# A change to a kernel

A Trainium2 kernel in raw Bass. Each change is traced through the code before it is run; then its result is given, and at the end why.

## The inputs

From the reference program:

~~~python
D_MODEL = 1024
BATCH = 1
SEQ = 512
DEPTH = 1
D_MIX = D_MODEL
HEAD_DIM = 64
D_ATTN = D_MIX // 2
N_HEADS = D_ATTN // HEAD_DIM
D_CONV = D_MIX - D_ATTN
D_IN = 3 * D_ATTN + 2 * D_CONV
CONV_WIDTH = 31
DILATED_BRANCHES = ((128, 1), (512, 4), (2048, 16))
ATTN_BLOCK = 128
N_GROUPS = 4
EXPERTS_PER_GROUP = 8
N_EXPERTS = N_GROUPS * EXPERTS_PER_GROUP
TOP_K_INNER = 2
D_EXPERT = D_MODEL // 2
MOE_BLOCK = 256
NORM_EPS = 1e-6
N_MOD = 6
CHUNK = 64
Q_BLOCK = 128
N_META = 16
SB_HEADS = 8
SB_HEAD_DIM = 64
GLA_HEADS = 4
GLA_HEAD_DK = 128
GLA_HEAD_DV = 256
GATE_RANK = 16
GATE_TAU = 16.0
D_FF = 2816
CONV_W = 3
N_BRANCHES = 2
EPS = 1e-6
SB_WIDTH = SB_HEADS * SB_HEAD_DIM
GLA_K_WIDTH = GLA_HEADS * GLA_HEAD_DK
GLA_V_WIDTH = GLA_HEADS * GLA_HEAD_DV
IN_WIDTHS = (SB_WIDTH, SB_WIDTH, SB_WIDTH, GLA_K_WIDTH, GLA_K_WIDTH, GLA_V_WIDTH, GLA_V_WIDTH, GATE_RANK, N_BRANCHES * D_MODEL)
_drawn_inputs = setup_inputs
def setup_inputs(seed=0):
    out = dict(first_inputs(seed))
    for name, value in second_inputs(seed + 1).items():
        if name != "x":
            out[name + "_2"] = value
    return out
def setup_inputs(seed=0):
    import zlib
    import numpy as np
    out = dict(_drawn_inputs(seed))
    spreads = {}
    factors = {'b_mod': 2.709,
     'g_norm1': 5.246,
     'conv_b': 8.0,
     'conv_ln_g': 7.401,
     'conv_ln_b': 7.242,
     'g_norm2': 3.135,
     'b_router_group': 8.0,
     'b_router_expert': 7.546,
     'gla_head_norm_2': 4.907,
     'norm_mix_post_2': 3.483,
     'norm_ffn_pre_2': 3.2,
     'conv_b_2': 5.098,
     'norm_ffn_post_2': 4.93}
    for name, (base, spread) in spreads.items():
        noise = np.random.default_rng([zlib.crc32(name.encode()), seed]).standard_normal(out[name].shape)
        drawn = base * np.exp(spread * noise) if base else spread * noise
        out[name] = __import__('jax').numpy.asarray(drawn.astype(out[name].dtype))
    for name, factor in factors.items():
        out[name] = (out[name] * factor).astype(out[name].dtype)
    return out
~~~

## The kernel

This version passes the check below. Parts that the changes do not touch are left out, as marked.

~~~python
import math
from contextlib import ExitStack
import concourse.bass as bass
from concourse import mybir
ALU = mybir.AluOpType
ACT = mybir.ActivationFunctionType
F32 = mybir.dt.float32
I32 = mybir.dt.int32
F32R = mybir.dt.float32r
U32 = mybir.dt.uint32
AX_X = mybir.AxisListType.X
P = 128
D = 1024
KT = D // P
SEQ = 512
TT = SEQ // P
META = 16
L2 = SEQ + META
HALF = L2 // 2
# ... lines 20 to 25 left out
CM = 512 // P
SLOPES = [2.0 ** (-8.0 * (h + 1) / HEADS) for h in range(HEADS)]
GROUPS, PER_GROUP, EXPERTS, FE = 4, 8, 32, 512
BR = 64
# ... lines 30 to 35 left out
GH, DK, DV = 4, 128, 256
LEVELS = 7
FF = 2816
FM = FF // P
# ... lines 40 to 48 left out
def columns_chunk(w, c0, width=512):
# ... lines 50 to 53 left out
def build_program(nc, a, out):
    ctx = ExitStack()
    with ctx:
        fixed = 24070
        fixed_mem = ctx.enter_context(nc.sbuf_tensor("fixed", [P, fixed], F32))
        psum = ctx.enter_context(nc.psum_tensor("psum", [P, 8, 512], F32))
# ... lines 60 to 71 left out
        before = region(P)
# ... lines 73 to 78 left out
        res = region(TT * D).rearrange("p (t n) -> p t n", t=TT)
# ... lines 80 to 102 left out
        with nc.sbuf_tensor("first_block_memory", [P, 14576], F32) as arena:
            g["arena"] = arena
            with nc.sbuf_tensor("token_parts1", [P, 2, KT, SEQ], F32R) as hTP:
# ... lines 106 to 108 left out
            with nc.sbuf_tensor("attention_memory", [P, 16400], F32) as late:
# ... lines 110 to 124 left out
        with nc.sbuf_tensor("linear_memory", [P, 14410], F32) as arena:
# ... lines 126 to 131 left out
        g["xP"] = ctx.enter_context(nc.sbuf_tensor("mix_parts", [P, 2, KT, L2], F32R))[:, :, :, :]
        g["arena"] = ctx.enter_context(nc.sbuf_tensor("mix_memory", [P, 5960], F32))
# ... lines 134 to 137 left out
def col(g, name):
    at = 0
# ... lines 140 to 164 left out
class Mods:
    def __init__(self, g, arrived, column_arrived):
        at = RAW_SLOTS * RAW
        flat = g["ring"].rearrange("p s n -> p (s n)")
        self.slots = [flat[:, at + i * CHUNK:at + (i + 1) * CHUNK] for i in range(MOD_SLOTS)]
        self.rows = [flat[:, at + i * 2048:at + (i + 1) * 2048] for i in range(COLUMN_SLOTS)]
        self.w, self.arrived, self.column_arrived, self.read = g["a"]["w_mod"][0], arrived, column_arrived, {}
    def load_rows(self, sp, k):
        sp.dma_start(self.rows[k % COLUMN_SLOTS], self.w[k * P:(k + 1) * P, 0:2048]).then_inc(
# ... lines 174 to 188 left out
def mod_step(g, dve, step, w, chunk, k):
    acc = g["modacc"][:, 512 * chunk:512 * chunk + 512]
    step(dve.scalar_tensor_tensor(out=acc, in0=w[:, k, :], scalar=g["csil"][:, k:k + 1], in1=acc,
                                  op0=ALU.mult, op1=ALU.add))
# ... lines 193 to 205 left out
def input_projection(g):
    nc, a, psum, arena = g["nc"], g["a"], g["psum"], g["arena"]
    mods, parts, small, hTP, res = g["mods"], g["parts1"], g["small"], g["hTP"], g["res"]
# ... lines 209 to 217 left out
    squares = arena[:, 10240:10240 + D]
# ... lines 219 to 232 left out
    ss, rstd = small[:, 8:12], small[:, 12:16]
# ... lines 234 to 240 left out
    with ExitStack() as cx:
# ... lines 242 to 277 left out
        def _(pe):
# ... lines 279 to 295 left out
            for rows, n, at in ((rows1, N1, 0), (rows2, N2, N1), (rows3, N3, N1 + N2)):
                pe.transpose(psum[:, COLS_BANK, at:at + n], rows[0:n, :], ident[0:n, 0:n]).then_inc(cols_ps, 1)
# ... lines 298 to 337 left out
        def _(act):
            def normed_row(k):
# ... lines 340 to 343 left out
                act.activation(hTP[:, 0, k, :], psum[:, 4 + k % 4, :], ACT.Identity, bias=modc[:, k:k + 1],
                               scale=A[:, k:k + 1]).then_inc(h_high, 1)
            def take(n):
# ... lines 347 to 352 left out
                elif n < 12:
                    act.activation(qT[:, m, :], src, ACT.Copy, scale=HD ** -0.5).then_inc(taken, 1)
# ... lines 355 to 371 left out
            act.dma_start(rows3[0:3 * FM, :], a["conv_w_2"][0].rearrange("j (m p) -> (j m) p", p=P)).then_inc(params, 16)
# ... lines 373 to 377 left out
            for t in range(TT):
                if t:
                    act.wait_ge(ssq, t)
                act.activation(squares, res[:, t, :], ACT.Square, accum_out=ss[:, t:t + 1]).then_inc(ssq, 1)
            act.wait_ge(var, 1)
            act.activation(rstd, rstd, ACT.Sqrt).then_inc(root, 1)
# ... lines 384 to 404 left out
        def _(dve):
# ... lines 406 to 424 left out
            dve.tensor_scalar(rstd, ss, 1.0 / D, EPS, ALU.mult, ALU.add).then_inc(var, 1)
            dve.wait_ge(root, 1)
            step(dve.reciprocal(rstd, rstd))
            for t in range(TT):
                dve.tensor_scalar(xn[:, t, :], res[:, t, :], rstd[:, t:t + 1], None, ALU.mult).then_inc(normed, 1)
# ... lines 430 to 468 left out
        def _(sp):
            sp.dma_start(res, a["x"][0].rearrange("(t p) n -> p t n", p=P)).then_inc(x_in, 16)
# ... lines 471 to 501 left out
        last = pe.transpose(g["psum"][:, 4 + k % 4, t * P:(t + 1) * P], g["xn"][:, t, k * P:(k + 1) * P], g["ident"])
    return last
def idle_products(g, pe, bank, count):
    for _ in range(count):
        pe.matmul(g["psum"][:, bank, :], g["ident"], g["constants"], start=True, stop=True)
def zero_stores(g, sp):
    table = g["dram"]["y"].rearrange("(b p) n -> p b n", p=P)
    per = BLOCKS * BR // P // ZERO_STORES
    def until(n):
        for i in range(g["zero_issued"][0], n):
            sp.dma_start(table[:, i * per:(i + 1) * per, :], g["meta"].unsqueeze(1).to_broadcast([P, per, D])).then_inc(
# ... lines 513 to 515 left out
def attention_and_conv(g):
    nc, a, psum, arena = g["nc"], g["a"], g["psum"], g["arena"]
# ... lines 518 to 529 left out
    squares = flat[:, 10240:12288].rearrange("p (m n) -> p m n", m=CM)
# ... lines 531 to 538 left out
    with ExitStack() as cx:
# ... lines 540 to 546 left out
        mean_ps, cent, sq, var_ps = sem("mean_in_psum"), sem("centred"), sem("squared"), sem("variance_in_psum")
# ... lines 548 to 550 left out
        def _(pe):
# ... lines 552 to 599 left out
            def spread():
                for m in range(CM):
                    pe.wait_ge(sq, m + 1)
# ... lines 603 to 636 left out
        def _(act):
# ... lines 638 to 664 left out
            for s in range(STEPS + 2):
# ... lines 666 to 672 left out
                if s == CONV_END + 2:
                    for m in range(CM):
                        act.wait_ge(cent, m + 1)
                        act.activation(squares[:, m, :], y[:, m, :], ACT.Square).then_inc(sq, 1)
# ... lines 677 to 748 left out
def output_and_routing(g, sem, dma_sem):
    nc, a, psum, late, dram = g["nc"], g["a"], g["psum"], g["late"], g["dram"]
    mixA, y, modacc, res = g["mixA"], g["y"], g["modacc"], g["res"]
    ident, ones, small = g["ident"], g["ones"], g["small"]
    gt1, sh2, sc2 = (modacc[:, o:o + D] for o in (2048, 3072, 4096))
    g2, squares = modacc[:, 0:D], modacc[:, D:2 * D]
# ... lines 755 to 757 left out
    tmp = late[:, 2064:3088].rearrange("p (i n) -> p i n", i=2)
    variance, deviation = late[:, 3088:3600], late[:, 3600:4112]
    EXPERTS_AT = 2 * GROUPS
    RL = EXPERTS_AT + EXPERTS
    ss, rstd, eps_col = small[:, 8:12], small[:, 12:16], small[:, 56:57]
# ... lines 763 to 786 left out
    both, earlier, where = tiles(EXPERTS), tiles(EXPERTS), tiles(EXPERTS)
# ... lines 788 to 813 left out
    def route_sync(sp):
        sp.dma_start(g2, a["g_norm2"].to_broadcast([P, D])).then_inc(loads, 16)
# ... lines 816 to 821 left out
        for i, (sem, count) in enumerate(((ready, 2 * TT - 1), (ready, 2 * TT), (h2s, 2 * TT), (h2_low, TT), (r_ps, TT)), 2):
            sp.wait_ge(sem, count)
            if sem is h2_low:
# ... lines 825 to 834 left out
    def route_pe(pe):
# ... lines 836 to 884 left out
        rows = lambda x: x.rearrange("p t n -> p (t n)")
# ... lines 886 to 893 left out
    def route_act(act):
        act.wait_ge(vr, 1)
        act.activation(deviation, variance, ACT.Sqrt).then_inc(rt, 1)
        for m in range(CM):
            act.wait_ge(z_ok, m + 1)
            act.activation(y[:, m, :], y[:, m, :], ACT.Silu, bias=col(g, "conv_ln_b")[:, m:m + 1],
                           scale=col(g, "conv_ln_g")[:, m:m + 1]).then_inc(conv_out, 1)
        act.wait_ge(eps_ok, 1)
        for t in range(TT):
            act.wait_ge(x1, 2 * t + 2)
            act.activation(squares, res[:, t, :], ACT.Square, accum_out=ss[:, t:t + 1]).then_inc(ssq, 1)
            act.wait_ge(ssq, t + 1)
            act.activation(rstd[:, t:t + 1], ss[:, t:t + 1], ACT.Sqrt, bias=eps_col, scale=1.0 / D).then_inc(root, 1)
# ... lines 907 to 917 left out
    def route_dve(dve, choose_first_rows):
        step = Steps(dve, dstep)
        def half_rows(t, n):
# ... lines 921 to 923 left out
            dve.tensor_tensor(tmp[:, n, :], psum[:, i % 4, :], gt1[:, cols], ALU.mult).then_inc(taken, 1)
            dve.wait_ge(taken, i + 1)
            dve.tensor_tensor(res[:, t, cols], res[:, t, cols], tmp[:, n, :], ALU.add).then_inc(x1, 1)
# ... lines 927 to 969 left out
        dve.tensor_scalar(variance, psum[:, 7, :], 1.0 / 512, EPS, ALU.mult, ALU.add).then_inc(vr, 1)
# ... lines 971 to 974 left out
        for h in range(2):
            rows = slice(BR * h, BR * h + BR)
            step(dve.tensor_copy(g["gt2"][rows, 0:512], modacc[rows, 5120 + 512 * h:5632 + 512 * h]))
        dve.wait_ge(loads, 16 * 5)
        step(dve.scalar_tensor_tensor(out=sc2.rearrange("p (k n) -> p k n", k=KT), in0=sc2.rearrange("p (k n) -> p k n", k=KT),
                                      scalar=1.0, in1=strided(g2, KT), op0=ALU.add, op1=ALU.mult))
# ... lines 981 to 1025 left out
        step(dve.scalar_tensor_tensor(out=counted, in0=is_twin, scalar=-float(BR), in1=counts, op0=ALU.mult, op1=ALU.add))
# ... lines 1027 to 1030 left out
        step(dve.scalar_tensor_tensor(out=spot, in0=is_spot, scalar=twin[:, 0:1], in1=spot, op0=ALU.mult, op1=ALU.subtract))
        step(dve.tensor_tensor(spot, spot, iota[:, 0:EXPERTS], ALU.add))
        step(dve.scalar_tensor_tensor(out=sent, in0=spot, scalar=TWIN + 0.5, in1=spot, op0=ALU.is_ge, op1=ALU.add))
        step(dve.tensor_tensor(sent, sent, is_twin, ALU.add))
        step(dve.scalar_tensor_tensor(out=shift, in0=sent, scalar=-float(BR), in1=ends[:, 0:EXPERTS], op0=ALU.mult, op1=ALU.add))
        step(dve.tensor_scalar(shift, shift, float((FIRST_MORE - 1) * BR), None, ALU.add))
        step(dve.scalar_tensor_tensor(out=where, in0=by_tile(is_twin), scalar=-float(BR), in1=ranks, op0=ALU.mult, op1=ALU.add))
        step(dve.scalar_tensor_tensor(out=over, in0=where, scalar=BR - 0.5, in1=by_tile(shift), op0=ALU.is_ge, op1=ALU.mult))
        step(dve.tensor_tensor(where, over, where, ALU.add))
        step(dve.scalar_tensor_tensor(out=where, in0=by_tile(sent), scalar=float(BR), in1=where, op0=ALU.mult, op1=ALU.add))
# ... lines 1041 to 1046 left out
        step(dve.scalar_tensor_tensor(out=counted, in0=is_twin, scalar=surplus[:, 0:1], in1=counts, op0=ALU.mult, op1=ALU.subtract))
        step(dve.scalar_tensor_tensor(out=counted, in0=is_spot, scalar=surplus[:, 0:1], in1=counted, op0=ALU.mult, op1=ALU.subtract))
# ... lines 1049 to 1065 left out
        step = Steps(dve, late_step)
# ... lines 1067 to 1092 left out
def load_expert(g, sp, i, e=None):
# ... lines 1094 to 1100 left out
def experts(g):
    nc, psum, dram, late, arena = g["nc"], g["psum"], g["dram"], g["late"], g["arena"]
# ... lines 1103 to 1129 left out
    with ExitStack() as cx:
# ... lines 1131 to 1208 left out
        def _(pe):
# ... lines 1210 to 1242 left out
            def down(b, slot, arrived):
                pe.wait_ge(ht_ok, b + 1)
                wait(pe, y_sb, b)
                pe.wait_ge(w_in[slot], arrived)
                w = slots[slot].rearrange("p (k n) -> p k n", k=4)
                for q in range(4):
                    for h in range(2):
                        last = pe.matmul(psum[half(h), BY, :], hT[:, q * BR:(q + 1) * BR], w[:, q, 512 * h:512 * h + 512],
                                         start=(q == 0), stop=(q == 3))
                last.then_inc(w_read, 1)
# ... lines 1253 to 1263 left out
            def more_rows(i):
# ... lines 1265 to 1272 left out
                down(b, *where[2])
# ... lines 1274 to 1292 left out
            for b in range(FIRST_MORE):
# ... lines 1294 to 1304 left out
                down(b, *where[2])
# ... lines 1306 to 1348 left out
        def _(dve):
# ... lines 1350 to 1373 left out
            def take_y(b):
                dve.wait_ge(w_read, b * 3 + 3)
                j, stored = stored_before(b)
                wait(dve, y_st[j], stored)
# ... lines 1378 to 1380 left out
            def choose_own():
                dve.wait_ge(routed, 1)
                at = iota[:, 0:BR].unsqueeze(1).to_broadcast([P, 2, BR])
                first = found[:, 0, 0:P].rearrange("p (i n) -> p i n", i=2)
                for t in range(TT):
                    weights = [g["weight"][:, 2 * t + k:2 * t + k + 1] for k in range(2)]
                    step(dve.tensor_scalar(first, at, g["own"][:, t:t + 1], weights[0], ALU.is_equal, ALU.mult))
                    step(dve.tensor_scalar(own_pick[:, t, :, :], at, g["own"][:, TT + t:TT + t + 1], weights[1],
# ... lines 1389 to 1433 left out
RAW_SLOTS, RAW = 3, 2048
BIG = SLOTS * CHUNK - RAW_SLOTS * RAW
PIECE2 = 1024
W_SLOTS = 4
class Parts:
# ... lines 1439 to 1444 left out
        self.last = [max(p for p, piece in enumerate(pieces) if piece[0] == c) for c in range(len(chunks))]
    def raw(self, c):
        at = (c % RAW_SLOTS) * RAW
        return self.ring[:, at:at + RAW]
# ... lines 1449 to 1459 left out
    def slot(self, p, part):
        where = self.pieces[p][2]
        if where >= W_SLOTS:
            at = 2 * (where - W_SLOTS)
            return self.spare[at + part]
        return self.weights[:, where, part, :]
    def views(self, p, part):
        c, cut, _, _, shape = self.pieces[p]
# ... lines 1468 to 1483 left out
        c, _, _, before, _ = self.pieces[p]
        act.wait_ge(self.arrived[c % RAW_SLOTS], 16 * (c // RAW_SLOTS + 1))
        if before in self.done:
# ... lines 1487 to 1495 left out
        _, out = self.views(p, 1)
# ... lines 1497 to 1499 left out
def columns(w, c0, width=256):
    def make(slot):
        dst = slot[:, 0:KT * width].rearrange("p (k n) -> p k n", k=KT)
        return dst, w[:, c0:c0 + width].rearrange("(k p) n -> p k n", p=P)
    return make
def block_of_rows(w, r0, k, c0, width):
    def make(slot):
        dst = slot[:, 0:k * width].rearrange("p (k n) -> p k n", k=k)
        return dst, w[r0:r0 + k * P, c0:c0 + width].rearrange("(k p) n -> p k n", p=P)
    return make
def later_weights(g):
# ... lines 1511 to 1515 left out
        for cut, k, where, before in cuts:
# ... lines 1517 to 1519 left out
    def cut_of(k0, k, width):
        return lambda raw: raw[:, k0 * width:(k0 + k) * width].rearrange("p (k n) -> p k n", k=k)
# ... lines 1522 to 1547 left out
    for c in range(2):
        halves = [lambda raw, i=i: raw.rearrange("p (k n) -> p k n", k=4)[:, :, i * 256:(i + 1) * 256] for i in range(2)]
        two(block_of_rows(a["w_sb_out_2"][0], 0, 4, 512 * c, 512), halves, 4)
    assert len(pieces) == WO_AT
    rows = [cut_of(0, 2, 512), cut_of(2, 2, 512)]
    places = [[(4, MSB_AT + 7), (5, MSB_AT + 7)], [(1, WO_AT - 4), (2, WO_AT - 3)],
              [(3, WO_AT - 2), (0, WO_AT - 1)], [(6, WO_AT - 1), (7, WO_AT - 1)]]
    for i in range(4):
        add(block_of_rows(a["w_o_2"][0], 512 * (i % 2), 4, 512 * (i // 2), 512),
            *[(rows[j], 2) + places[i][j] for j in range(2)])
    assert len(pieces) == UP_AT
    for j in range(FM // 2):
# ... lines 1560 to 1568 left out
    for i in range(FM // 2):
        two(block_of_rows(a["w_ffn_down_2"][0], 2 * P * i, 2, 0, D), [cut_of(0, 1, D), cut_of(1, 1, D)], 1)
# ... lines 1571 to 1573 left out
DOWN_AT = UP_AT + 2 * FM
def three(pe, out, x, w, start, stop):
    pe.matmul(out, x(0), w(0), start=start, stop=False)
    pe.matmul(out, x(0), w(1), start=False, stop=False)
    return pe.matmul(out, x(1), w(0), start=False, stop=stop)
def turned(pe, out, w, x, lo, width, k_tiles=KT, m0=0):
    for k in range(k_tiles):
        last = three(pe, out, lambda part: w(part)[:, k, m0:m0 + P], lambda part: x(part)[:, k, lo:lo + width],
                     k == 0, k == k_tiles - 1)
    return last
LEAD_GROUP = 32
def lead_rows(pe, g, out, p):
# ... lines 1586 to 1589 left out
    for k in range(KT):
        at = LEAD_GROUP * (k % 4)
        last = pe.matmul(out[at:at + META, :], lead[:, k, :], w[:, k, :], start=(k < 4), stop=(k >= 4))
# ... lines 1593 to 1595 left out
        last = dve.tensor_tensor(dst, dst, src[LEAD_GROUP * i:LEAD_GROUP * i + META, :], ALU.add)
# ... lines 1597 to 1599 left out
def token_columns(t):
    return slice(META + t * P, META + (t + 1) * P) if t < TT else slice(0, P)
def combine(g, sem, dma_sem):
    a, psum, rows_memory, dram = g["a"], g["psum"], g["rows_memory"], g["dram"]
    res, meta, ident, small = g["res"], g["meta"], g["ident"], g["small"]
# ... lines 1605 to 1608 left out
    squares, meta_squares = ring[:, 0:D], g["arena"][:, 4096:5120]
    hn = late[:, 2064:4112].rearrange("p (i n) -> p i n", i=2)
    gfin, gpre = late[:, 5136:6160], late[:, 6160:7184]
    ss, rstd, ss2, rstd2 = small[:, 8:12], small[:, 12:16], small[:, 16:21], small[:, 24:29]
# ... lines 1613 to 1622 left out
    def prepare_sync(sp):
# ... lines 1624 to 1626 left out
        sp.dma_start(gpre, a["norm_mix_pre_2"].to_broadcast([P, D])).then_inc(loads, 16)
        sp.dma_start(gfin, a["g_final"].rearrange("(a n) -> a n", a=1).to_broadcast([P, D])).then_inc(loads, 16)
# ... lines 1629 to 1651 left out
    def mix_more(dve):
        dve.wait_ge(more_in, 16 * 2 * TT)
        for i in range(2 * TT):
            dve.scalar_tensor_tensor(out=res[:, i // 2, :], in0=y_more[:, i, :], scalar=weight[:, i:i + 1], in1=res[:, i // 2, :],
# ... lines 1656 to 1658 left out
    def finish_dve(dve):
        step = Steps(dve, dstep)
        def add(t):
            dve.wait_ge(mixed_ps, t + 1)
            for half in range(2):
                c = slice(512 * half, 512 * half + 512)
                last = dve.tensor_tensor(res[:, t, c], res[:, t, c], psum[:, BANKS[t + 1] + half, :], ALU.add)
            last.then_inc(mixed, 1)
        def last_norm(t):
            dve.wait_ge(root, t + 1)
            step(dve.reciprocal(rstd[:, t:t + 1], rstd[:, t:t + 1]))
            dve.scalar_tensor_tensor(out=res[:, t, :], in0=res[:, t, :], scalar=rstd[:, t:t + 1], in1=gfin,
                                     op0=ALU.mult, op1=ALU.mult).then_inc(x3, 1)
        def pre_norm(t):
            i, n = t + 1, P if t >= 0 else META
            src, out = (res[:, t, :], hn[:, i % 2, :]) if t >= 0 else (meta, meta)
# ... lines 1675 to 1702 left out
    def squares_of(act, src, out, n, done, count):
        if squared[0]:
            act.wait_ge(*squared[0])
        act.activation((squares if n == P else meta_squares)[0:n, :], src, ACT.Square, accum_out=out).then_inc(done, 1)
        squared[0] = (done, count)
    squared = [None]
    def second_half(act, t):
# ... lines 1710 to 1712 left out
        squares_of(act, (res[:, t, :] if t >= 0 else meta[0:META, :]), ss2[0:n, i:i + 1], n, ssq2, i + 1)
        act.wait_ge(ssq2, i + 1)
        act.activation(rstd2[0:n, i:i + 1], ss2[0:n, i:i + 1], ACT.Sqrt, bias=eps_col[0:n, :], scale=1.0 / D).then_inc(root2, 1)
# ... lines 1716 to 1719 left out
    def finish_act(act):
# ... lines 1721 to 1724 left out
        def first_half(t):
            act.wait_ge(mixed, t + 1)
            squares_of(act, res[:, t, :], ss[:, t:t + 1], P, ssq, t + 1)
            act.wait_ge(ssq, t + 1)
            act.activation(rstd[:, t:t + 1], ss[:, t:t + 1], ACT.Sqrt, bias=eps_col, scale=1.0 / D).then_inc(root, 1)
# ... lines 1730 to 1747 left out
    def finish_pe(pe, n):
# ... lines 1749 to 1751 left out
        def mix(t):
# ... lines 1753 to 1761 left out
            for half in range(2):
                rows = slice(BR * half, BR * half + BR)
                last = pe.matmul(psum[:, bank + half, :], g["own_rows"][rows, t * P:(t + 1) * P], g["own_y"][rows, :],
# ... lines 1765 to 1796 left out
UP_PARTS = ((META - HISTORY, 256 + HISTORY), (META + 256, 256))
Z_AT = {3: 0, 2: 128, 1: 384, 0: 768}
Z_META = 1280
Z_ALL = Z_META + L2
K_ROWS, LATER_KEYS = META + 2 * P, META + 2 * P
def stick_breaking(g):
    nc, a, psum, arena, big = g["nc"], g["a"], g["psum"], g["arena"], g["big"]
# ... lines 1804 to 1815 left out
    k2 = [src[:, at:at + K_ROWS] for src, at in [(big, 6336 + K_ROWS * n) for n in range(4)] +
# ... lines 1817 to 1823 left out
    PIECES = (("0", 0, 0, 0), ("x", 1, 1, 0), ("1", 0, 2, 0), ("2", 1, 7, 0), ("3", 1, 7, 2 * P), ("m", 1, 7, 3 * P))
    RESTS = (2, 3, 1, 0, "x", "m")
    row_outputs = [(c, t) for c in range(2) for t in (TT, *range(TT))]
    with ExitStack() as cx:
# ... lines 1828 to 1840 left out
        def _(pe):
            for n in range(EARLY):
                pe.nop().then_inc(ready, 1)
            def project(n):
# ... lines 1845 to 1848 left out
                lo, width = columns_of(first, i)
                turned(pe, psum[:, BANKS[n % 8], 0:width], w, x, lo, width).then_inc(ready, 1)
                if i == 1:
                    parts.read_by(first + m, ready, n + 1)
            def project_rows(r):
# ... lines 1854 to 1866 left out
                for j in range(2):
                    w = parts.use(pe, V_AT + 2 * c + j)
                    for k in range(4):
                        last = three(pe, psum[:, row_bank(n), 0:256], lambda part: hnP[:, part, 4 * j + k, cols],
# ... lines 1871 to 1885 left out
            def scores(h):
                for n, (i, r, bank, at) in enumerate(PIECES):
                    row = slice(HD * r, HD * r + HD)
                    if h and n < 4:
                        pe.wait_ge(z_sb, 6 * (h - 1) + n + 1 if n < 3 else 6 * h)
                    if i == "m":
                        out, k, q = psum[0:META, bank, at:at + META], k2[h][row, 0:META], q2[row, h, 0:META]
                    elif i == "x":
                        out, k, q = psum[:, bank, :], k2[h][row, 0:P], q2[row, h, META:]
                    else:
                        t = int(i)
                        lo, first = META + t * P, (0, P, META, META + P)[t]
                        out, k, q = psum[:, bank, at:at + L2 - lo], k2[h][row, first:first + P], q2[row, h, lo:]
# ... lines 1899 to 1919 left out
            def values(h):
                w = zbuf[:, h % 3, :]
                hc = slice(h * HD, (h + 1) * HD)
# ... lines 1923 to 1955 left out
        def _(act):
            def take_projection(n):
# ... lines 1958 to 1960 left out
                lo, width = columns_of(first, half)
                for r in range(2):
                    src, h = bank[HD * r:HD * r + HD, :], 2 * m + r
                    if first == Q_AT:
                        for d in range(2):
                            last = act.activation(q2[HD * d:HD * d + HD, h, lo:lo + width], src[:, 0:width], ACT.Copy, scale=HD ** -0.5)
# ... lines 1967 to 1974 left out
            def take_rows(r):
# ... lines 1976 to 1980 left out
                rows = P if t < TT else META
                act.activation(v[0:rows, t, c * 256:(c + 1) * 256], psum[0:rows, row_bank(n), 0:256], ACT.Copy).then_inc(taken, 1)
# ... lines 1983 to 1985 left out
            def log_term(h):
# ... lines 1987 to 1991 left out
                step(act.activation(t, t, ACT.Exp, scale=-1.0))
# ... lines 1993 to 1999 left out
            def take(h):
# ... lines 2001 to 2006 left out
                act.activation(gq[:, h // 2, (h % 2) * HALF:(h % 2 + 1) * HALF], psum[:, 6, META:META + HALF], ACT.Copy,
                               scale=DK ** -0.5).then_inc(q_sb, 1)
# ... lines 2009 to 2030 left out
        def _(dve):
# ... lines 2032 to 2034 left out
            def take_scores(h, n):
                z = zbuf[:, h % 3, :]
                i, _, bank, at = PIECES[n]
# ... lines 2038 to 2040 left out
                if i == "m":
                    last = dve.tensor_tensor(z[0:META, Z_META:Z_META + META], psum[0:META, bank, at:at + META], future[0:META, 0:META], ALU.add)
                elif i == "x":
                    last = dve.tensor_copy(z[0:META, Z_META + META:], psum[0:META, bank, :])
                else:
                    t = int(i)
                    w, o, src = (TT - t) * P, Z_AT[t], psum[:, bank, at:]
# ... lines 2048 to 2067 left out
            def exponent(h, n):
# ... lines 2069 to 2071 left out
                if i == "m":
                    rows, lo, w = META, Z_META, META
                elif i == "x":
                    rows, lo, w = META, Z_META + META, 512
                else:
                    rows, lo, w = P, Z_AT[i], (TT - i) * P
                dve.tensor_tensor(s[0:rows, lo:lo + w], z[0:rows, lo:lo + w], psum[0:rows, bank, 0:w], ALU.subtract).then_inc(arg_ok, 1)
# ... lines 2079 to 2111 left out
def gated_linear(g):
    nc, a, psum, arena, big, small = g["nc"], g["a"], g["psum"], g["arena"], g["big"], g["small"]
    parts, hnP, ones, ident = g["parts"], g["hnP"], g["ones"], g["ident"]
    GW = GH * L2
# ... lines 2116 to 2124 left out
    v = arena[:, o:o + (TT + 1) * D].rearrange("p (t n) -> p t n", t=TT + 1)
    o += (TT + 1) * D
# ... lines 2127 to 2137 left out
    squares = arena[:, o + GW:o + GW + DV]
    masks = g["gt2"][:, 0:LEVELS * P].rearrange("p (l n) -> p l n", l=LEVELS)
    xor = g["gt2"][:, LEVELS * P:LEVELS * P + P]
    rows = g["gt2"]
# ... lines 2142 to 2144 left out
    ss, rstd = small[:, 344:348], small[:, 348:352]
# ... lines 2146 to 2149 left out
    def halves(x, l):
# ... lines 2151 to 2159 left out
    with ExitStack() as cx:
# ... lines 2161 to 2171 left out
        sq, var, root = sem("out_squares"), sem("out_variance"), sem("out_root")
# ... lines 2173 to 2185 left out
        def _(pe):
# ... lines 2187 to 2206 left out
            def level(n, l):
                qq, kk = (q, k) if l is None else (qe, ke)
                if l is not None:
# ... lines 2210 to 2212 left out
                for h in range(GH):
# ... lines 2214 to 2216 left out
                    if l is None or (2 << l) <= META:
# ... lines 2218 to 2220 left out
            def value_rows(r):
# ... lines 2222 to 2231 left out
                for j in range(2):
                    w = parts.use(pe, GV_AT + 2 * c + j)
                    for kk in range(4):
                        last = three(pe, out, lambda part: hnP[:, part, 4 * j + kk, cols],
# ... lines 2236 to 2259 left out
            for c, (c0, n) in enumerate(span):
# ... lines 2261 to 2279 left out
                lo, width = UP_PARTS[c % 2]
                turned(pe, psum[:, 7, 0:width], w, x, lo, width).then_inc(gr_ps, 1)
# ... lines 2282 to 2287 left out
                for half in range(2):
                    if c:
                        pe.wait_ge(oT_ok, 2 * (c - 1) + half + 1)
                    for kk in range(4):
                        last = pe.transpose(psum[:, 5 + half, kk * P:kk * P + n],
                                            rows[0:n, (4 * half + kk) * P:(4 * half + kk + 1) * P], ident[0:n, 0:n])
                    last.then_inc(oT_ps, 1)
        @block.scalar
        def _(act):
            step = Steps(act, astep)
            def take(n, dst, rows_, width, scale=1.0, func=ACT.Copy, bias=None):
                act.wait_ge(ready, n + 1)
                kw = {} if bias is None else {"bias": bias}
                act.activation(dst, psum[0:rows_, BANKS[n % 3], 0:width], func, scale=scale, **kw).then_inc(taken, 1)
# ... lines 2302 to 2307 left out
            for h in range(GH):
                for i in range(2):
                    take(LR + 2 + 2 * h + i, half(qe, h, i), P, HALF, scale=-1.0, func=ACT.Identity, bias=nbias[:, h:h + 1])
# ... lines 2311 to 2313 left out
            step(act.activation(flat(e), flat(e), ACT.Exp, scale=-1.0))
# ... lines 2315 to 2328 left out
            for n in range(LEVELS):
                act.wait_ge(diff, n + 1)
                act.activation(level_part(e, n), level_part(e, n), ACT.Exp, scale=1.0 / 16).then_inc(e_ok, 1)
# ... lines 2332 to 2335 left out
            act.activation(flat(e), flat(cs), ACT.Exp, scale=-1.0 / 16).then_inc(qd_e, 1)
            act.wait_ge(q_done, 1)
            for h in range(GH):
                for c, (c0, n) in enumerate(span):
                    last = act.activation(e[:, h, c0:c0 + n], cs[:, h, c0:c0 + n], ACT.Exp, scale=1.0 / 16, bias=nlast[:, h, c:c + 1])
# ... lines 2341 to 2355 left out
            for c, (c0, n) in enumerate(span):
# ... lines 2357 to 2359 left out
                for h in range(GH):
                    if 4 * c + h:
                        act.wait_ge(sq, 4 * c + h)
                    act.activation(squares[0:n, :], psum[0:n, 1 + h // 2, (h % 2) * DV:(h % 2 + 1) * DV], ACT.Square,
                                   accum_out=ss[0:n, h:h + 1]).then_inc(sq, 1)
                act.wait_ge(var, c + 1)
                act.activation(rstd[0:n, :], rstd[0:n, :], ACT.Sqrt).then_inc(root, 1)
# ... lines 2367 to 2369 left out
                for h in range(GH - BY_ACT, GH):
                    last = act.activation(rows[0:n, h * DV:(h + 1) * DV], psum[0:n, 1 + h // 2, (h % 2) * DV:(h % 2 + 1) * DV],
                                          ACT.Copy, scale=rstd[0:n, h:h + 1])
                last.then_inc(rows_act, 1)
                act.wait_ge(gr_ps, c + 1)
                width = UP_PARTS[c % 2][1]
                act.activation(gr[:, c, 0:width], psum[:, 7, 0:width], ACT.Copy).then_inc(gr_sb, 1)
# ... lines 2377 to 2380 left out
        def _(dve):
# ... lines 2382 to 2388 left out
                step(dve.scalar_tensor_tensor(out=masks[:, l, :], in0=xor, scalar=1.0, in1=g["before"], op0=ALU.is_equal,
                                              op1=ALU.mult))
# ... lines 2391 to 2399 left out
            def exponents(l):
                left, right, mid = halves(cs, l)
                eleft, eright, _ = halves(e, l)
                dve.tensor_tensor(eleft, left, mid, ALU.subtract)
                dve.tensor_tensor(eright, mid, right, ALU.subtract).then_inc(diff, 1)
            def take_level(n, l):
                dve.wait_ge(lv_ps, n + 1)
                m = ident if l is None else masks[:, l, :]
# ... lines 2408 to 2411 left out
                if l is None or (2 << l) <= META:
# ... lines 2413 to 2424 left out
            for l in range(LEVELS):
                dve.wait_ge(e_ok, l + 1)
                el, er, _ = halves(e, l)
                kl, _, _ = halves(k, l)
                _, qr, _ = halves(q, l)
                kel, _, _ = halves(ke, l)
                _, qer, _ = halves(qe, l)
# ... lines 2432 to 2452 left out
            for c, (c0, n) in enumerate(span):
# ... lines 2454 to 2465 left out
                dve.wait_ge(sq, 4 * c + 4)
                if c:
                    dve.wait_ge(rows_act, c)
                dve.tensor_scalar(rstd[0:n, :], ss[0:n, :], 1.0 / DV, EPS, ALU.mult, ALU.add).then_inc(var, 1)
                dve.wait_ge(root, c + 1)
                dve.reciprocal(rstd[0:n, :], rstd[0:n, :]).then_inc(inverse, 1)
# ... lines 2472 to 2474 left out
                for h in range(GH - BY_ACT):
                    last = dve.tensor_scalar(rows[0:n, h * DV:(h + 1) * DV], psum[0:n, 1 + h // 2, (h % 2) * DV:(h % 2 + 1) * DV],
                                             rstd[0:n, h:h + 1], None, ALU.mult)
# ... lines 2478 to 2482 left out
            sp.dma_start(wup, a["w_gk_up_2"][0]).then_inc(small_in, 16)
            parts.load_until(sp, 21)
    parts.new_phase()
class PostNorm:
    def __init__(self, g, sem, small_at, meta_first=False):
        self.g, s, self.meta_first = g, g["small"], meta_first
        self.parts = s[:, small_at:small_at + 10].rearrange("p (t n) -> p t n", n=2)
        self.ss, self.rstd = s[:, small_at + 10:small_at + 15], s[:, small_at + 15:small_at + 20]
        self.sq, self.var, self.root, self.added = sem("row_squares"), sem("row_variance"), sem("row_root"), sem("rows_added")
    def rows(self, t):
# ... lines 2493 to 2520 stand in the diff
def mix_and_project(g):
    nc, a, psum, arena, big, small = g["nc"], g["a"], g["psum"], g["arena"], g["big"], g["small"]
    parts, hnP, xP, ident, sbT, oT = g["parts"], g["hnP"], g["xP"], g["ident"], g["sbT"], g["oT"]
    flat_hn = hnP.rearrange("p i k n -> p (i k n)")
    sbP = flat_hn[:, 0:8 * L2].rearrange("p (i k n) -> p i k n", i=2, k=4)
    sg_gla = arena[:, 0:8 * L2].rearrange("p (k n) -> p k n", k=KT)
    sg_sb = big[:, 0:8 * L2].rearrange("p (k n) -> p k n", k=KT)
    gpre = big[:, 7656:7656 + D]
    tmp = big[:, 8680:8680 + 2 * HALF].rearrange("p (i n) -> p i n", i=2)
    gain = g["gt2"]
    part, squares = arena[:, 0:D], arena[:, D:2 * D]
    hn = arena[:, 2 * D:4 * D].rearrange("p (i n) -> p i n", i=2)
    ss, rstd = small[:, 400:405], small[:, 405:410]
# ... lines 2534 to 2538 left out
    bank = lambda n: psum[:, BANKS[n % 4], 0:UP_PARTS[n % 2][1]]
    gate_of = lambda n: tmp[:, n % 2, 0:UP_PARTS[n % 2][1]]
    with ExitStack() as cx:
# ... lines 2542 to 2551 left out
        post = PostNorm(g, sem, 360, meta_first=True)
# ... lines 2553 to 2561 left out
        def _(pe):
# ... lines 2563 to 2597 left out
            for t in range(TT + 1):
                if t >= 2:
                    pe.wait_ge(post.added, t - 1)
                cols = token_columns(t - 1) if t else slice(META - HISTORY, META - HISTORY + P)
                for j, n in WO_FIRST if t == 0 else WO_ORDER:
# ... lines 2603 to 2605 left out
                    for k in range(2):
                        last = three(pe, psum[:, WB[t % 2][n], :], lambda i: xP[:, i, 2 * j + k, cols],
# ... lines 2608 to 2616 left out
            pe.wait_ge(post.added, TT)
            lo, width = UP_PARTS[0]
            turned(pe, psum[:, FFN_BANKS[0], 0:width], parts.use(pe, UP_AT), linear, lo, width)
            turned(pe, psum[:, FFN_BANKS[2], 0:256], parts.use(pe, UP_AT + 1), linear, META, 256)
            turn(TT)
            pe.wait_ge(post.added, TT + 1)
            turned(pe, psum[:, FFN_BANKS[3], 0:width], parts.use(pe, UP_AT + 2), linear, lo, width)
        @block.scalar
        def _(act):
# ... lines 2626 to 2664 left out
            def second_half(t):
                rows, n = post.rows(t)
                act.wait_ge(post.added, t + 1)
                act.wait_ge(post.sq, 2 * t + 2)
                if t:
                    act.wait_ge(sq2, t)
                act.activation(squares[0:n, :], rows, ACT.Square, accum_out=ss[0:n, t:t + 1]).then_inc(sq2, 1)
                act.wait_ge(var2, t + 1)
                act.activation(rstd[0:n, t:t + 1], ss[0:n, t:t + 1], ACT.Sqrt).then_inc(root2, 1)
# ... lines 2674 to 2678 left out
            for t in range(TT + 2):
                if t <= TT:
# ... lines 2681 to 2683 left out
                    post.act(act, t, WB[t % 2], squares)
# ... lines 2685 to 2694 left out
        def _(dve):
# ... lines 2696 to 2739 left out
            def rows_out(t):
                rows, n = post.rows(t)
                dve.wait_ge(sq2, t + 1)
                dve.tensor_scalar(ss[0:n, t:t + 1], ss[0:n, t:t + 1], 1.0 / D, EPS, ALU.mult, ALU.add).then_inc(var2, 1)
                dve.wait_ge(root2, t + 1)
                step(dve.reciprocal(rstd[0:n, t:t + 1], rstd[0:n, t:t + 1]))
                if t >= 2:
                    dve.wait_ge(hn_ps, 2 * (t - 1))
                dve.scalar_tensor_tensor(out=hn[0:n, t % 2, :], in0=rows, scalar=rstd[0:n, t:t + 1], in1=gpre[0:n, :],
# ... lines 2749 to 2755 left out
            for t in range(TT + 1):
                post.dve(dve, step, t, WB[t % 2], gain, part)
                dve.wait_ge(post.added, t + 1)
# ... lines 2759 to 2768 left out
        def _(sp):
            sp.dma_start(gain, a["norm_mix_post_2"].to_broadcast([P, D])).then_inc(loads, 16)
            sp.dma_start(gpre, a["norm_ffn_pre_2"].to_broadcast([P, D])).then_inc(loads, 16)
# ... lines 2772 to 2774 left out
def feed_forward(g):
    nc, a, psum, arena, big, small = g["nc"], g["a"], g["psum"], g["arena"], g["big"], g["small"]
    parts, xP, res = g["parts"], g["xP"], g["res"]
    IN_BIG = 20
    products = [big[:, 512 * m:512 * m + 512] for m in range(IN_BIG)]
    products += [g["gt2"][:, 512 * m:512 * m + 512] for m in range(FM - IN_BIG)]
    AHEAD = 8
    prodP = g["hnP"].rearrange("p i k n -> p (i k n)")[:, 0:AHEAD * 2 * SEQ].rearrange("p (s i n) -> p s i n", s=AHEAD, i=2)
    gain, part, squares = (arena[:, o:o + D] for o in (0, D, 2 * D))
    y = arena[:, 3 * D:4 * D].rearrange("p (i n) -> p i n", i=2)
    UP = SEQ + 2
    up = arena[:, 4 * D:4 * D + 2 * UP].rearrange("p (i n) -> p i n", i=2)
    tokens = lambda i: xP[:, i]
    BANKS = FFN_BANKS
    convw = lambda j, m: g["convw2"][:, j * FM + m:j * FM + m + 1]
    with ExitStack() as cx:
        sem, dma_sem = g["semaphores"](cx)
        loads, stored = dma_sem("ffn_gain_loaded"), dma_sem("output_stored")
# ... lines 2793 to 2795 left out
        down_read, acc = sem("down_pieces_read"), sem("down_in_psum")
        post = PostNorm(g, sem, 420)
        block = cx.enter_context(nc.Block())
        @block.tensor
        def _(pe):
# ... lines 2801 to 2807 left out
            for m in range(FM):
                w = parts.use(pe, UP_AT + 2 * m)
                for i, (lo, width) in enumerate(UP_PARTS):
                    n = 3 * m + i
                    if n == 0:
                        pe.nop().then_inc(ready, 1)
                    elif n != 3:
                        turned(pe, bank(n)[:, 0:width], w, tokens, lo, width).then_inc(ready, 1)
                parts.read_by(UP_AT + 2 * m, ready, 3 * m + 2)
                w = parts.use(pe, UP_AT + 2 * m + 1)
                c = slice(256 if m == 0 else 0, SEQ)
# ... lines 2819 to 2842 stand in the diff
                if m >= AHEAD:
                    act.wait_ge(down_read, m - AHEAD + 1)
                act.activation(prodP[:, m % AHEAD, 0, :], products[m], ACT.Copy).then_inc(prod_high, 1)
        def low_product(dve, m):
            if m < FM:
                dve.wait_ge(prod_high, m + 1)
                dve.tensor_tensor(prodP[:, m % AHEAD, 1, :], products[m], prodP[:, m % AHEAD, 0, :].bitcast(F32),
                                  ALU.subtract).then_inc(prod_low, 1)
        @block.scalar
        def _(act):
            for m in range(FM):
                if m >= 2:
                    act.wait_ge(conv_ok, m - 1)
                at = 0
                for i, (_, width) in enumerate(UP_PARTS):
                    act.wait_ge(ready, 3 * m + i + 1)
                    act.activation(up[:, m % 2, at:at + width], psum[:, BANKS[(3 * m + i) % 6], 0:width], ACT.Copy).then_inc(taken, 1)
                    at += width
                if m:
                    parts.high(act, UP_AT + 2 * m + 3)
                parts.high(act, UP_AT + 2 * m + 4)
                if m:
                    act.wait_ge(conv_ok, m)
                    act.activation(y[:, (m - 1) % 2, :], y[:, (m - 1) % 2, :], ACT.Gelu_apprx_tanh).then_inc(act_ok, 1)
                if 2 <= m < AHEAD + 2:
                    high_product(act, m - 2)
            act.wait_ge(conv_ok, FM)
            act.activation(y[:, (FM - 1) % 2, :], y[:, (FM - 1) % 2, :], ACT.Gelu_apprx_tanh).then_inc(act_ok, 1)
            parts.high(act, UP_AT + 2 * FM + 3)
            for m in range(FM - W_SLOTS):
# ... lines 2873 to 2880 stand in the diff
            def conv(m):
                dve.wait_ge(taken, 2 * m + 2)
                src, dst = up[:, m % 2, :], y[:, m % 2, :]
                if m >= 2:
                    dve.wait_ge(prod_ok, m - 1)
                step(dve.tensor_scalar(dst, src[:, 0:SEQ], convw(0, m), col(g, "conv_b_2")[:, m:m + 1], ALU.mult, ALU.add))
                step(dve.scalar_tensor_tensor(out=dst, in0=src[:, 1:SEQ + 1], scalar=convw(1, m), in1=dst, op0=ALU.mult, op1=ALU.add))
                dve.scalar_tensor_tensor(out=dst, in0=src[:, 2:SEQ + 2], scalar=convw(2, m), in1=dst, op0=ALU.mult,
                                         op1=ALU.add).then_inc(conv_ok, 1)
            def product(m):
                dve.wait_ge(act_ok, m + 1)
# ... lines 2892 to 2894 left out
            for m in range(FM):
# ... lines 2896 to 2898 left out
                    parts.low(dve, UP_AT + 2 * m + 3)
                parts.low(dve, UP_AT + 2 * m + 4)
                if 2 <= m < AHEAD + 2:
                    low_product(dve, m - 2)
            product(FM - 1)
            parts.low(dve, UP_AT + 2 * FM + 3)
            for m in range(FM - W_SLOTS):
                parts.low(dve, DOWN_AT + W_SLOTS + m)
                low_product(dve, AHEAD + m)
            dve.wait_ge(loads, 16)
# ... lines 2909 to 2923 stand in the diff
        "g_final", "meta_tokens_2", "norm_mix_pre_2", "w_in_2", "w_gk_up_2", "b_gk_2", "gla_head_norm_2", "w_sb_out_2",
        "w_gla_out_2", "w_o_2", "norm_mix_post_2", "norm_ffn_pre_2", "w_ffn_up_2", "w_ffn_gate_2", "conv_w_2", "conv_b_2",
        "w_ffn_down_2", "norm_ffn_post_2"]
def kernel(**inputs):
    import numpy as _np
    import concourse.bacc as _bacc
    from concourse import mybir as _mybir
    from concourse.bass_utils import run_bass_kernel_spmd as _run
    nc = _bacc.Bacc("TRN2", target_bir_lowering=False, num_devices=1, dynamic_dma_scratch_size=8192)
    arrays, args = {}, {}
# ... lines 2934 to 2937 left out
    out = nc.dram_tensor("out_0_dram", (1, SEQ, D), _mybir.dt.float32, kind="ExternalOutput").ap()
# ... lines 2939 to 2941 left out
~~~

## The check

Each version is built for the chip and then run in the instruction-level simulator with its race detector on. The run must end, and the outputs must be finite and agree with the reference within bounds. A version can fail by a data race, a semaphore race, a deadlock, NaN or inf, wrong values, a read of memory that it has not written, or a refusal by the build. The simulator fills memory that was never written with NaN and refuses most reads of bytes that still belong to an earlier tile. The race detector takes semaphore waits and drains, with what follows from them, as order. Queue order serves between TensorE's matmuls and transposes, except in the row-tile case below; on another engine it does not order a compute instruction's write after an earlier compute instruction's read, whatever the distance. It also counts as data races, when nothing orders them, two engines on one PSUM bank and 32-partition quadrant, reads included; two matmuls from different row tiles of one tiling mode into one bank and quadrant; and two Pool instructions in which different Q7 cores both read or both write the same 16 partitions, the cores being counted from each operand's start partition. A wait on an engine's compute instruction covers its earlier compute instructions. Most reads of SBUF or PSUM bytes last written under another tensor's name are refused, padding included.

## Change 1, to the kernel above

~~~diff
--- before.py
+++ after.py
@@ -2493,28 +2493,35 @@
         if self.meta_first:
             return (self.g["res"][:, t - 1, :], P) if t else (self.g["meta"][0:HISTORY, :], HISTORY)
         return self.g["res"][:, t, :], P
-    def act(self, act, t, banks, squares):
+    def act(self, act, t, banks, squares, halves=None):
         _, n = self.rows(t)
         for i, bank in enumerate(banks):
+            if halves is not None:
+                act.wait_ge(halves, 2 * t + i + 1)
             if 2 * t + i:
                 act.wait_ge(self.sq, 2 * t + i)
             act.activation(squares[0:n, 0:512], self.g["psum"][0:n, bank, :], ACT.Square,
                            accum_out=self.parts[0:n, t, i:i + 1]).then_inc(self.sq, 1)
         act.wait_ge(self.var, t + 1)
         act.activation(self.rstd[0:n, t:t + 1], self.ss[0:n, t:t + 1], ACT.Sqrt).then_inc(self.root, 1)
-    def dve(self, dve, step, t, banks, gain, tmp):
-        rows, n = self.rows(t)
+    def scale(self, dve, step, t):
+        _, n = self.rows(t)
         rstd = self.rstd[0:n, t:t + 1]
         dve.wait_ge(self.sq, 2 * t + 2)
         step(dve.tensor_tensor(self.ss[0:n, t:t + 1], self.parts[0:n, t, 0:1], self.parts[0:n, t, 1:2], ALU.add))
         dve.tensor_scalar(self.ss[0:n, t:t + 1], self.ss[0:n, t:t + 1], 1.0 / D, EPS, ALU.mult, ALU.add).then_inc(self.var, 1)
         dve.wait_ge(self.root, t + 1)
         step(dve.reciprocal(rstd, rstd))
+        return rstd
+    def dve(self, dve, step, t, banks, gain, tmp):
+        rows, n = self.rows(t)
+        rstd = self.scale(dve, step, t)
         for i, bank in enumerate(banks):
             c = slice(512 * i, 512 * i + 512)
             step(dve.scalar_tensor_tensor(out=tmp[0:n, c], in0=self.g["psum"][0:n, bank, :], scalar=rstd, in1=gain[0:n, c],
                                           op0=ALU.mult, op1=ALU.mult))
         dve.tensor_tensor(rows, rows, tmp[0:n, 0:D], ALU.add).then_inc(self.added, 1)
+BY_ROWS = 3
 FFN_BANKS = (2, 0, 3, 1, 4, 5)
 WO_ORDER = [(j, n) for n in range(2) for j in range(4)]
 WO_FIRST = [(0, 0), (1, 0), (2, 0), (0, 1), (3, 0), (1, 1), (2, 1), (3, 1)]
@@ -2819,24 +2826,25 @@
                 turned(pe, bank(3 * m + 2)[:, c], w, tokens, META + c.start, SEQ - c.start).then_inc(ready, 2 if m == 0 else 1)
                 parts.read_by(UP_AT + 2 * m + 1, ready, 3 * m + 3)
             pe.wait_ge(prod_ok, FM)
-            def down(m, t):
+            def down(m, t, i):
                 w = parts.by_part(DOWN_AT + m)
-                for i in range(2):
-                    last = three(pe, psum[:, 2 * t + i, :], lambda part: prodP[:, m % AHEAD, part, t * P:(t + 1) * P],
-                                 lambda part: w(part)[:, 0, 512 * i:512 * i + 512], m == 0, m == FM - 1)
-                return last
-            for m in range(FM - 2):
+                return three(pe, psum[:, 2 * t + i, :], lambda part: prodP[:, m % AHEAD, part, t * P:(t + 1) * P],
+                             lambda part: w(part)[:, 0, 512 * i:512 * i + 512], m == 0, m == FM - 1)
+            for m in range(FM - BY_ROWS):
                 pe.wait_ge(prod_low, m + 1)
                 parts.use(pe, DOWN_AT + m)
                 for t in range(TT):
-                    last = down(m, t)
+                    for i in range(2):
+                        last = down(m, t, i)
                 last.then_inc(down_read, 1)
                 parts.read_by(DOWN_AT + m, down_read, m + 1)
             pe.wait_ge(prod_low, FM)
             parts.use(pe, DOWN_AT + FM - 1)
             for t in range(TT):
-                down(FM - 2, t)
-                down(FM - 1, t).then_inc(acc, 1)
+                for i in range(2):
+                    for m in range(FM - BY_ROWS, FM):
+                        last = down(m, t, i)
+                    last.then_inc(acc, 1)
         def high_product(act, m):
             if m < FM:
                 act.wait_ge(prod_ok, m + 1)
@@ -2873,8 +2881,9 @@
                 parts.high(act, DOWN_AT + W_SLOTS + m)
                 high_product(act, AHEAD + m)
             for t in range(TT):
-                act.wait_ge(acc, t + 1)
-                post.act(act, t, (2 * t, 2 * t + 1), squares)
+                post.act(act, t, (2 * t, 2 * t + 1), squares, acc)
+            act.wait_ge(post.added, TT + 1)
+            act.dma_start(g["out"][0, 3 * P:4 * P, 512:1024], res[:, TT - 1, 512:1024]).then_inc(stored, 16)
         @block.vector
         def _(dve):
             step = Steps(dve, dstep)
@@ -2909,15 +2918,25 @@
             for t in range(TT):
                 if t:
                     dve.wait_ge(post.added, t)
-                post.dve(dve, step, t, (2 * t, 2 * t + 1), gain, part)
+                for i in range(2):
+                    c = slice(512 * i, 512 * i + 512)
+                    dve.wait_ge(acc, 2 * t + i + 1)
+                    step(dve.tensor_tensor(part[:, c], psum[:, 2 * t + i, :], gain[:, c], ALU.mult))
+                rstd = post.scale(dve, step, t)
+                width = D if t < TT - 1 else 512
+                for at in range(0, D, width):
+                    c = slice(at, at + width)
+                    dve.scalar_tensor_tensor(out=res[:, t, c], in0=part[:, c], scalar=rstd, in1=res[:, t, c],
+                                             op0=ALU.mult, op1=ALU.add).then_inc(post.added, 1)
         @block.sync
         def _(sp):
             sp.dma_start(gain, a["norm_ffn_post_2"].to_broadcast([P, D])).then_inc(loads, 16)
             parts.load_until(sp, len(parts.chunks))
             for t in range(TT):
+                c = slice(0, D if t < TT - 1 else 512)
                 sp.wait_ge(post.added, t + 1)
-                sp.dma_start(g["out"][0, t * P:(t + 1) * P, :], res[:, t, :]).then_inc(stored, 16)
-            sp.wait_ge(stored, 16 * TT)
+                sp.dma_start(g["out"][0, t * P:(t + 1) * P, c], res[:, t, c]).then_inc(stored, 16)
+            sp.wait_ge(stored, 16 * (TT + 1))
     parts.new_phase()
 _INS = ["x", "c", "w_mod", "b_mod", "g_norm1", "w_in", "conv_w", "conv_b", "conv_ln_g", "conv_ln_b", "w_out", "g_norm2",
         "w_router_group", "b_router_group", "w_router_expert", "b_router_expert", "w_exp_gate", "w_exp_up", "w_exp_down",
~~~

### Trace

1. Inventory, in diff order.
 - `PostNorm.act` gains `halves=None`, with a wait at `2 * t + i + 1` before each Square of a PSUM bank.
 - `PostNorm.dve` is split: `scale` holds the `sq` wait, `ss`, `var`, `root` and the reciprocal; `dve` calls it and keeps its two products and its add.
 - `BY_ROWS = 3` is new.
 - PE tail: `down(m, t, i)` does one half; the loop stops at `FM - 3`; the tail runs (t, i) outermost and m = 19..21 inside; `acc` rises once per half.
 - ACT tail: `post.act(..., acc)`, then a wait on `added` 5 and a DMA of the last half row.
 - DVE tail: products of PSUM banks `2 * t + i` into `part`, then `scale`, then an in-place update of `res`, in two halves at t = 3.
 - SP tail: half width at t = 3; the final wait is `16 * (TT + 1)`.

2. PE loop bounds. FM = 2816 / 128 = 22, so the first loop runs m = 0..18 and the tail takes 19, 20, 21. Is each (bank, m) product done exactly once? The first loop covers t = 0..3 and i = 0, 1 for m = 0..18; the tail covers the same eight banks for 19..21. Start is `m == 0` and stop is `m == FM - 1`, so every bank opens at m = 0 and closes at m = 21. Each half has its own 2 KiB bank `2 * t + i`, so no group clears another's written bits. The sums are complete.

3. Are the operands of pieces 19 and 20 present without their own `parts.use`? `pe.wait_ge(prod_low, FM)` needs 22, and low products are issued in order, so 19..21 are covered. `prodP` slots are 19 % 8 = 3, 4 and 5, all distinct. For weights, only `parts.use(pe, DOWN_AT + FM - 1)` stands. On DVE, `parts.low` runs pieces in ascending order, the last being 4 + 17 = 21. The bodies of `use` and `low` are left out, so exactly what the wait names cannot be printed; what can be said is that the wait on the last piece concerns an instruction issued after those of 19 and 20, and a wait on an engine's compute instruction covers its earlier compute instructions.

4. Could the conversions starve, now that `down_read` reaches only 19? `high_product` waits for `m - AHEAD + 1`, at most 21 - 8 + 1 = 14. Weights have `W_SLOTS = 4`; if slots are reused four pieces on, piece 21 needs piece 17 read, which is `down_read` 18. The count of 19 meets it. The slot table itself is left out, but three tail pieces fit within four slots. No cycle shows here.

5. `acc` counts. PE increments at (0,0), (0,1), (1,0) and so on to (3,1): values 1..8. ACT waits for `2 * t + i + 1`: 1, 2 at t = 0; 5, 6 at t = 2; 7, 8 at t = 3. DVE waits for the same values. An engine-attached increment fires on completion of the matmul, and matmuls complete in program order by the Trainium skill's TensorE page. PE writes therefore precede both readers' reads of a bank. The other caller, in the mix phase, passes no `halves` and keeps its order.

6. The two readers of one bank. ACT, at t = 0, i = 0: `act.wait_ge(halves, 1)`, no `sq` wait since `2 * t + i` is 0, then Square reads `psum[0:128, 0, :]`. DVE, at t = 0, i = 0: `dve.wait_ge(acc, 1)`, then `tensor_tensor(part[:, c], psum[:, 0, :], gain[:, c], ALU.mult)` reads the same bank, all four quadrants. Does any wait put one before the other? In the removed form `post.dve` first did `dve.wait_ge(self.sq, 2 * t + 2)` and only then read PSUM, so both Squares were done. Now that wait sits inside `scale`, called after both PSUM products.

7. A search for an indirect edge. DVE before the product has `dve.wait_ge(loads, 16)`, which is a DMA, and earlier `parts.low` and `low_product` waits, which name ACT work issued before the Squares. In the other direction ACT waits on `acc`, then on `sq` of its own Squares; its first wait on DVE in this tail is `act.wait_ge(self.var, t + 1)`, after both Squares. DVE's `step` orders DVE with itself. So Square(bank 0) and product(bank 0) are unordered, released by the same increment. The same holds at t = 0, i = 1 on bank 1 at `acc` 2.

8. Middle and last trips. At t = 2, DVE has passed `added` 2 and ACT has passed `root` work for t = 1; both then wait for `acc` 5 and read bank 4, with no edge between them. At t = 3 both meet at bank 6 on 7 and bank 7 on 8. The fault is on all eight banks.

9. Does a read against a read matter? The check counts two engines on one PSUM bank and 32-partition quadrant, reads included. The Trainium skill's PSUM page says ScalarE-read with VectorE-read on one bank and quadrant raises `PSUM_COLLISION`, with wrong data for the readers. The pair is unordered whatever the timing, so it does not depend on a lucky schedule.

10. Remaining places: `part`. It is rewritten at t after `dve.wait_ge(post.added, t)`, which covers the read of `part` by the previous update. `gain` is behind `loads`. The PSUM product has one PSUM tensor input, within the one-PSUM-input rule. `rstd` is read after a stepped reciprocal.

11. `added` counts: 1, 2, 3, then 4 and 5 at t = 3. SP at t = 3 waits for 4 and reads columns 0:512, already written; ACT waits for 5 and reads 512:1024. The DVE update of the second half and SP's DMA are on disjoint columns. In-place `res` is element by element within one instruction.

12. `stored`: four SP DMAs and one ACT DMA give 5 × 16 = 80, and the only wait is for 80, the full total. No partial wait can be met by a mixture. The ACT queue may issue a DMA. This closes.

13. Weighing. Counts, slots, sums and stores hold on the printed lines, and no operand looks illegal. The one fault is that moving DVE's PSUM reads ahead of the `sq` wait leaves them unordered with ACT's Squares on the same bank, from t = 0 on. The forecast is a data race reported as a PSUM bank conflict between ScalarE and VectorE.

Verdict before the run: it fails with a data race (chance of passing: 4 in 100).

### Result

The version failed with a data race.

~~~text
PsumBankConflict: PSUM bank conflict (core 0): Activation READ(psum) and the earlier DVE READ(psum) both use PSUM bank 0, partitions 0-31, and nothing orders them: the earlier instruction is DVE instruction #1394 and engine Activation is only synchronized with DVE instructions through #1393.
Prior Instruction I-17428 : DVE TensorTensor wait:S[down_in_psum]>=1 out=[dt.float32@mix_memory_set+1024:[[5960, 128], [1, 512]]] in=[dt.float32@psum_set:[[4096, 128], [1, 512]], dt.float32@mix_memory_set:[[5960, 128], [1, 512]]] op=AluOpType.mult  update:S[ffn_dve_step]++1
Current Instruction I-17004 : ACT Activation wait:S[down_in_psum]>=1 out=[dt.float32@mix_memory_set+2048:[[5960, 128], [1, 512]], dt.float32@fixed_set+17698:[[24070, 128], [1, 1]]] in=[dt.float32@psum_set:[[4096, 128], [1, 512]], 0, 1, 0] func=ActivationFunctionType.Square  update:S[row_squares]++1
~~~

## Trying a fix

Step 6 found this fault. The Activation is the Square of `psum[0:n, 0, :]`, the DVE TensorTensor #1394 is the product into `part`, and both wait only for `down_in_psum` 1. The product must wait for its own bank's Square, `post.sq` at `2 * t + i + 1`.

~~~diff
--- before.py
+++ after.py
@@ -2921,5 +2921,5 @@
                 for i in range(2):
                     c = slice(512 * i, 512 * i + 512)
-                    dve.wait_ge(acc, 2 * t + i + 1)
+                    dve.wait_ge(post.sq, 2 * t + i + 1)
                     step(dve.tensor_tensor(part[:, c], psum[:, 2 * t + i, :], gain[:, c], ALU.mult))
                 rstd = post.scale(dve, step, t)
~~~

Each Square waits for `acc` and raises `sq` to `2 * t + i + 1`, so the new wait puts the product after both the matmuls and the Square of its bank, on all eight banks. Neither Square of a row needs that row's products, so no cycle arises. The risk left is a later fault in the split row, its two updates or its stores, which the early stop hid; their counts of 5 and 80 agree with the code. Chance of passing: 93 in 100.

The patched version passed the check.

The pass confirms that waiting for `post.sq` at `2 * t + i + 1` removes the reported conflict, and that the stores and counts the early stop hid hold in the simulator; the patched version was not run on a chip. It cures the fault. It gives up the overlap of each product with the Square of its own bank, while the products still precede `scale`. The mix phase keeps its `sq` wait ahead of its products.

## Why change 1 failed

The rule is the check's: two engines on one bank and quadrant conflict, reads included, unless something orders them. Before the change the `sq` wait in `PostNorm.dve` stood ahead of the PSUM products and kept them behind both Squares. The PSUM page of the Trainium skill reports that a ScalarE read overlapping a VectorE read there mostly returns wrong data, so on a chip wrong results are to be expected when the two reads overlap (not run).

The trace in hindsight. The forecast was right. Steps 6 and 7 decided it, and they hold. The message shows the fault at t = 0, i = 0; the other seven banks follow from the code, but no run shows them failing.

Steps 3 and 4 lean on left-out bodies of `use`, `low` and the slot table. The patched version keeps the PE, ACT and store changes and passed, which settles those doubts for the simulator.

To carry over. When a change moves one engine's PSUM access, read or write, ahead of a wait on another engine, check whether that wait also kept the two engines apart on the same bank and quadrant; a shared wait on the producing matmul does not order readers on two engines against each other.
